# Transformer stack with four attention groups, squared-ReLU MLP and layer norms

A Trainium2 kernel in raw Bass, and a series of changes to it. Each change is traced through the code, then its result is given.

The sync engine streams weight chunks into `raw`. The scalar engine rounds each two-row-block unit to a float32r high part, the vector engine subtracts to get the low part, and the tensor engine multiplies both against transposed activations in `act_a` or `act_b`, accumulating in the four banks of `pw`. The four banks of `pa` hold transposes and attention work: `turn_x` transposes pieces of the residual `y` there, `take_x` copies out the high part and `take_x_lo` the low part. GpSimd builds the masks and the position bias, scales `y` and adds nearly all of the layer-norm offset. Every engine runs one unrolled instruction stream, and only semaphore counts such as `xt_ps`, `a_hi`, `a_ready`, `hi_ready`, `lo_ready` and `unit_free` order one stream against another.

## The inputs

The reference program's inputs, by name, type and shape:

~~~text
x: float32 [1, 256, 2048]
w_in: float32 [2, 2048, 8336]
w_out: float32 [2, 2048, 2048]
lam_vecs: float32 [2, 4, 128]
a_norm_g: float32 [2, 256]
b_norm_g: float32 [2, 512]
c_norm_g: float32 [2, 512]
idx_k_norm_g: float32 [2, 128]
idx_k_norm_b: float32 [2, 128]
ln1_g: float32 [2, 2048]
ln1_b: float32 [2, 2048]
w_up: float32 [2, 2048, 8192]
w_down: float32 [2, 8192, 2048]
ln2_g: float32 [2, 2048]
ln2_b: float32 [2, 2048]
rel_bias: float32 [32, 8]
~~~

## The kernel

This version passes the check below. Parts that the changes do not touch are left out, as marked.

~~~python
import math
from contextlib import ExitStack
import concourse.bass as bass
import numpy as np
from concourse import mybir
F32 = mybir.dt.float32
F32R = mybir.dt.float32r
ALU = mybir.AluOpType
ACT = mybir.ActivationFunctionType
AX_X = mybir.AxisListType.X
P = 128
LN_EPS = 1e-5
RMS_EPS = 1e-5
NEG_INF = -1e30
TAKEN = -3e38
N_BUCKETS = 32
MAX_DISTANCE = 128
IDX_HEADS = 16
TOPK_CAP = 256
COLS = 512
PAIR = 2
RING = 4
WARM = 20
AHEAD = 2
def bucket_of(dist):
    half = N_BUCKETS // 2
    if dist < half:
        return max(dist, 0)
    f = np.float32
    large = half + int(f(np.log(f(dist) / f(half))) / f(math.log(MAX_DISTANCE / half)) * f(N_BUCKETS - half))
    return min(large, N_BUCKETS - 1)
def build(nc, x, w_in, w_out, lam_vecs, a_norm_g, b_norm_g, c_norm_g, idx_k_norm_g, idx_k_norm_b,
          ln1_g, ln1_b, w_up, w_down, ln2_g, ln2_b, rel_bias, out):
    _, SEQ, D = x.shape
    DEPTH, _, N_IN = w_in.shape
    D_FF = w_up.shape[2]
    HD = lam_vecs.shape[2]
    N_BIAS = rel_bias.shape[1]
    A_HEADS = D // 2 // (2 * HD)
    TOP_K = min(TOPK_CAP, SEQ // 4)
    SCALE = HD ** -0.5
    IDX_SCALE = IDX_HEADS ** -0.5 * HD ** -0.5
    ALPHA = (2 * DEPTH) ** 0.25
    LAM_INIT = [0.8 - 0.6 * math.exp(-0.3 * layer) for layer in range(DEPTH)]
    KT = D // P
    UNITS = KT // PAIR
    TT = SEQ // P
    HC = COLS // P
    LOAD = 4
    LOADS = KT // LOAD
# ... lines 51 to 53 left out
    A_Q, A_K, A_V, B_Q, B_K, B_V, C_Q, C_K, C_V, I_Q, I_K, I_W, END = at_
    assert END == N_IN
    KW = END - I_K
    IDX_CHUNKS = IDX_HEADS // HC
    KINDS = ["C", "A", "A", "B"]
    G = len(KINDS)
    MIX_ROWS = [3 * D // 4 // P, 0, D // 4 // P, D // 2 // P]
    PROJ = [("token", C_V, COLS), ("token", I_K, KW)] + [("feature", I_Q + i * COLS, COLS) for i in range(IDX_CHUNKS)]
    IKW, IDX0 = 1, 2
    QCH, KCH, VCH = [], [], []
# ... lines 64 to 70 left out
    SOFT = [KCH[g] + 1 for g in range(G)]
    N_PROJ = len(PROJ)
    N_OUT = D // COLS
    OUT0 = N_PROJ
    MLP0 = OUT0 + N_OUT
    QUARTERS = D_FF // D
    UPS = D // COLS
    Q_CHUNKS = UPS + N_OUT
    NC = MLP0 + QUARTERS * Q_CHUNKS
    LAST_OUT, LAST_DOWN = MLP0 - 1, NC - 1
    DOWN_LAST0 = NC - N_OUT
    ALL = DEPTH * NC
    KIND, WIDTH = [], []
# ... lines 84 to 88 left out
    CLOSING = [c % NC in (LAST_OUT, LAST_DOWN) for c in range(ALL)]
    OPENING = [c > 0 and c % NC in (0, MLP0) for c in range(ALL)]
# ... lines 91 to 99 left out
    FEATS = [sum(k == "feature" for k in KIND[:c]) for c in range(ALL)]
    UPS_BEFORE = [sum(KIND[d] == "feature" and d % NC >= MLP0 for d in range(c)) for c in range(ALL)]
    HID_L = QUARTERS * KT - (HC - TT)
    N_SOFT = (G - 1) * TT
    def x_count(e, t, j):
        return 2 * LOADS * e + (TT * j + t if e == 0 else LOADS * t + j) + 1
    def norm_count(n, t, j):
        return 2 * LOADS * n + LOADS * t + j + 1
    def hidden_count(layer, quarter, k):
        n = k + 1 if quarter > 0 else TT if k < HC else TT + k - HC + 1
        return layer * HID_L + (quarter * KT - (HC - TT) if quarter > 0 else 0) + n
    with ExitStack() as ctx:
        def sb(name, shape, dt=F32):
            return ctx.enter_context(nc.sbuf_tensor(name, shape, dt))
        def sem(name):
            return ctx.enter_context(nc.semaphore(name))
# ... lines 116 to 154 left out
        pw = ctx.enter_context(nc.psum_tensor("pw", [P, HC, COLS], F32))
        pa = ctx.enter_context(nc.psum_tensor("pa", [P, HC, COLS], F32))
        skew = nc.dram_tensor("skew", [P * N_BIAS, 3 * P], F32, kind="Internal").ap()
# ... lines 158 to 171 left out
        lam_products = work[:, 3072:3072 + 2 * HD].rearrange("p (m d) -> p m d", d=HD)
        hidden = k_t
        hidden_rows = v_r
        vec = work[:, 0:3072].rearrange("p (h j) -> p h j", h=N_BIAS)
        x_landed = [sem(f"x_landed{j}") for j in range(LOADS)]
        landed = [sem(f"landed{s}") for s in range(LOADS)]
        hi_ready = sem("hi_ready")
        lo_ready = sem("lo_ready")
        unit_free = sem("unit_free")
        bank_full = [sem(f"bank_full{b}") for b in range(HC)]
        bank_free = [sem(f"bank_free{b}") for b in range(HC)]
        half_copied = sem("half_copied")
        x_ready = sem("x_ready")
# ... lines 185 to 189 left out
        mix_ready = sem("mix_ready")
        rows_relu = sem("rows_relu")
        ht_ps = sem("ht_ps")
        hid_ready = sem("hid_ready")
        b_hi = sem("b_hi")
        b_ready = sem("b_ready")
        y_scaled = sem("y_scaled")
        kidx_var = sem("kidx_var")
        kidx_seed = sem("kidx_seed")
        kidx_ready = sem("kidx_ready")
        kidx_ps = sem("kidx_ps")
        kidx_sb = sem("kidx_sb")
        idx_ps = sem("idx_ps")
# ... lines 203 to 241 left out
        N_CONSTS = 4
# ... lines 243 to 245 left out
            def did(self, ins):
                ins.then_inc(self.sem, 1)
                self.n += 1
# ... lines 249 to 262 left out
        def before_unit(c, u):
            if CLOSING[c]:
                if u < RING:
                    return (c - N_OUT if c % NC == LAST_OUT else c - N_OUT, UNITS - 1)
                return c - 1, u
            if OPENING[c] and u >= RING:
                return c - 1, UNITS - 1
            if u >= RING:
                return c, u - RING
            return c - 1, u if c > 0 and OPENING[c - 1] else u + RING
# ... lines 273 to 275 left out
        def _(sp):
# ... lines 277 to 280 left out
            def load(c, s, src):
                if c > 0:
                    sp.wait_ge(lo_ready, (c - 1) * UNITS + LOAD // PAIR * (s + 1))
                nc.sync.dma_start(raw[:, LOAD * s:LOAD * (s + 1), 0:WIDTH[c]], src).then_inc(landed[s], 16)
            def load_gains(layer):
                if layer > 0:
                    sp.wait_ge(rows_ready, TT * G * layer)
                for dst, src in ((g_a, a_norm_g), (g_b, b_norm_g), (g_c, c_norm_g), (g_ik, idx_k_norm_g), (b_ik, idx_k_norm_b)):
                    nc.sync.dma_start(dst, src[layer:layer + 1, :].broadcast_to([P, src.shape[1]])).then_inc(gains_landed, 16)
                nc.sync.dma_start(lam_in, lam_vecs.rearrange("l m d -> l (m d)")[layer:layer + 1, :].broadcast_to([P, 4 * HD])) \
                    .then_inc(lam_landed, 16)
            for layer in range(DEPTH):
                for c, (_, col, width) in enumerate(PROJ):
                    for s in range(LOADS):
                        if layer == 0 and c == 0:
                            nc.sync.dma_start(y[:, :, s * COLS:(s + 1) * COLS], x_v[:, :, s * COLS:(s + 1) * COLS]) \
                                .then_inc(x_landed[s], 16)
                        load(layer * NC + c, s, in_v[layer, :, LOAD * s:LOAD * (s + 1), col:col + width])
                    if layer == 0 and c == IKW:
                        load_gains(0)
                for n in range(N_OUT):
                    for s in range(LOADS):
                        k = MIX_ROWS[s]
# ... lines 304 to 313 left out
            for t in range(TT):
                for j in range(LOADS):
                    cols = slice(j * COLS, (j + 1) * COLS)
                    sp.wait_ge(out_ready[t][j], 1)
                    nc.sync.dma_start(out_x[:, t, cols], y[:, t, cols]).then_inc(stored, 16)
            sp.wait_ge(stored, 16 * LOADS * TT)
        @block.gpsimd
        def _(pool):
            n_step = 0
            def mask(dst, cols, compare, base, mult, step_, fill, init):
                nonlocal n_step
                nc.gpsimd.memset(dst, init).then_inc(pool_step, 1)
                n_step += 1
                pool.wait_ge(pool_step, n_step)
                return nc.gpsimd.affine_select(out=dst, in_=dst, compare_op=compare, fill=fill, base=base,
                                               pattern=[[step_, cols]], channel_multiplier=mult)
            mask(ident[:], P, ALU.is_equal, 0, 1, -1, 0.0, 1.0).then_inc(consts, 1)
            mask(later[:], P, ALU.is_gt, 0, 1, -1, 0.0, 1.0).then_inc(consts, 1)
            mask(below[:], P, ALU.is_gt, 0, -1, 1, 0.0, 1.0).then_inc(consts, 1)
            mask(causal[:], SEQ, ALU.is_ge, P, 1, -1, NEG_INF, 0.0).then_inc(consts, 1)
            table = score[:, 0:N_BUCKETS * N_BIAS]
            nc.gpsimd.dma_start(table, rel_bias.rearrange("(o b) h -> o (b h)", o=1).broadcast_to([P, N_BUCKETS * N_BIAS])) \
                .then_inc(setup_dma, 16)
            pool.wait_ge(setup_dma, 16)
            table_v = table.rearrange("p (b h) -> p h b", h=N_BIAS)
            by_j = [bucket_of(SEQ - 1 - j) for j in range(3 * P)]
# ... lines 340 to 346 left out
            n_step += 1
            pool.wait_ge(pool_step, n_step)
            nc.gpsimd.dma_start(skew.rearrange("(p h) j -> p h j", p=P), vec).then_inc(setup_dma, 16)
            pool.wait_ge(setup_dma, 32)
            nc.gpsimd.dma_start(bias[:], bass.AP(tensor=skew.tensor, offset=P - 1,
                                                 ap=[[N_BIAS * 3 * P - 1, P], [3 * P, N_BIAS], [1, SEQ]])).then_inc(setup_dma, 16)
            pool.wait_ge(setup_dma, 48)
            nc.gpsimd.affine_select(out=bias[:], in_=bias[:], compare_op=ALU.is_ge, fill=NEG_INF, base=P,
                                    pattern=[[0, N_BIAS], [-1, SEQ]], channel_multiplier=1).then_inc(bias_ready, 1)
            def load_ln(layer, g, b):
                for dst, src in ((ln_g, g), (ln_b, b)):
                    nc.gpsimd.dma_start(dst, src[layer:layer + 1, :].broadcast_to([P, D])).then_inc(ln_landed, 16)
            def scale_y(e, t):
                pool.wait_ge(xt_ps, x_count(e, t, LOADS - 1))
                nc.gpsimd.tensor_scalar(y[:, t, :], y[:, t, :], ALPHA, 1.0, ALU.mult, ALU.mult).then_inc(y_scaled, 1)
            def add_offset(n, t, j, done):
                pool.wait_ge(gained, norm_count(n, t, j))
                cols = slice(j * COLS, (j + 1) * COLS)
                nc.gpsimd.tensor_tensor(y[:, t, cols], y[:, t, cols], ln_b[:, cols], ALU.add).then_inc(done, 1)
            for t in range(TT):
                scale_y(0, t)
            for layer in range(DEPTH):
                pool.wait_ge(mix_ready, TT * G * (layer + 1))
                load_ln(layer, ln1_g, ln1_b)
                pool.wait_ge(ln_landed, 64 * layer + 32)
                for t in range(TT):
                    for j in range(LOADS):
                        add_offset(2 * layer, t, j, x_ready)
                    scale_y(2 * layer + 1, t)
                pool.wait_ge(x_ready, norm_count(2 * layer, TT - 1, LOADS - 1))
                load_ln(layer, ln2_g, ln2_b)
                pool.wait_ge(ln_landed, 64 * layer + 64)
                for t in range(TT):
                    for j in range(LOADS):
                        if layer + 1 < DEPTH:
                            add_offset(2 * layer + 1, t, j, x_ready)
                        elif t == 0 or j % 2 == 0:
                            add_offset(2 * layer + 1, t, j, out_ready[t][j])
                    if layer + 1 < DEPTH:
                        scale_y(2 * layer + 2, t)
        @block.tensor
        def _(pe):
            def wait_bank(c, b):
                if USES[c][b] > 0:
                    pe.wait_ge(bank_free[b], USES[c][b])
            def feature_unit(c, u):
                hi, lo = unit_hi(c, u), unit_lo(c, u)
                pe.wait_ge(lo_ready, c * UNITS + u + 1)
                for n, b in enumerate(BANKS[c]):
                    if u == 0:
                        wait_bank(c, b)
                    cols = slice(n * P, (n + 1) * P)
                    for i in range(PAIR):
                        k = PAIR * u + i
                        nc.tensor.matmul(pw[:, b, :], hi[:, i, cols], act_a[:, k].rearrange("p a t -> p (a t)"),
                                         start=(k == 0), stop=False)
                    for i in range(PAIR):
                        k = PAIR * u + i
                        last = nc.tensor.matmul(pw[:, b, SEQ:2 * SEQ], lo[:, i, cols], act_a[:, k, 0, :],
                                                start=False, stop=(k == KT - 1))
                    if u == UNITS - 1:
                        last.then_inc(bank_full[b], 1)
                if u < UNITS - 1:
                    last.then_inc(unit_free, 1)
            def token_tile(c, u, t, src):
                hi, lo, width, b = unit_hi(c, u), unit_lo(c, u), WIDTH[c], BANKS[c][t]
                if u == 0:
                    wait_bank(c, b)
                for i in range(PAIR):
                    k = PAIR * u + i
                    x_hi, x_lo = src[:, k, 0, t * P:(t + 1) * P], src[:, k, 1, t * P:(t + 1) * P]
                    nc.tensor.matmul(pw[:, b, 0:width], x_hi, hi[:, i, :], start=(k == 0), stop=False)
                    nc.tensor.matmul(pw[:, b, 0:width], x_hi, lo[:, i, :], start=False, stop=False)
                    last = nc.tensor.matmul(pw[:, b, 0:width], x_lo, hi[:, i, :], start=False, stop=(k == KT - 1))
                if u == UNITS - 1:
                    last.then_inc(bank_full[b], 1)
                elif t == TT - 1:
                    last.then_inc(unit_free, 1)
            def token_unit(c, u, src):
                pe.wait_ge(lo_ready, c * UNITS + u + 1)
                for t in range(TT):
                    token_tile(c, u, t, src)
            def turn_x(e, t, j):
                slot = j
                if e == 0:
                    pe.wait_ge(x_landed[j], 16)
                    n = TT * j + t
                    slot = n % HC
                    if n >= HC:
                        pe.wait_ge(a_ready, n - HC + 1)
                else:
                    pe.wait_ge(x_ready, norm_count(e - 1, t, j))
                    if t > 0:
                        pe.wait_ge(a_ready, x_count(e, t - 1, j))
                for i in range(HC):
                    last = nc.tensor.transpose(pa[:, slot, i * P:(i + 1) * P],
                                               y[:, t, (HC * j + i) * P:(HC * j + i + 1) * P], ident[:])
                last.then_inc(xt_ps, 1)
# ... lines 445 to 452 left out
            def turn_k_idx(layer):
                pe.wait_ge(kidx_ready, layer + 1)
                for t in range(TT):
                    last = nc.tensor.transpose(pa[:, 3, t * P:(t + 1) * P], ikw[:, t, 0:HD], ident[:])
                last.then_inc(kidx_ps, 1)
# ... lines 458 to 531 left out
            def turn_rows(layer, g):
                for t in range(TT):
                    pe.wait_ge(rows_ready, TT * (G * layer + g) + t + 1)
                    for i in range(HC):
                        last = nc.tensor.transpose(pa[:, 2 + t, i * P:(i + 1) * P], rows[:, t, i * P:(i + 1) * P], ident[:])
                    last.then_inc(ot_ps, 1)
            def close_block(c, e):
                for t in range(TT):
                    for u in range(UNITS):
                        if t == 0:
                            pe.wait_ge(lo_ready, c * UNITS + u + 1)
                        token_tile(c, u, t, act_b)
                        if t > 0 and e < 2 * DEPTH and u >= UNITS - 3:
                            turn_x(e, 0, u - (UNITS - 3))
            def open_block(c, e):
                for t in range(TT):
                    for u in range(UNITS):
                        if t == 0:
                            pe.wait_ge(lo_ready, c * UNITS + u + 1)
                        if u % 2 == 0:
                            pe.wait_ge(a_ready, x_count(e, t, u // 2))
                        token_tile(c, u, t, act_a)
                        if t == 0:
# ... lines 555 to 562 left out
            def mixer(layer):
                for lc in range(MLP0):
                    c = layer * NC + lc
                    if OPENING[c]:
                        open_block(c, 2 * layer)
                        continue
                    if CLOSING[c]:
                        close_block(c, 2 * layer + 1)
                        continue
                    for u in range(UNITS):
                        if c == 0 and u % 2 == 0:
                            pe.wait_ge(a_ready, u + 2)
                        if lc == OUT0 and u % 2 == 0:
                            pe.wait_ge(mix_ready, TT * G * layer + u + 2)
                        if KIND[c] == "feature":
                            feature_unit(c, u)
                        else:
                            token_unit(c, u, act_a if lc < OUT0 else act_b)
                        if c == 0 and u < 2:
                            for t in range(TT):
                                turn_x(0, t, u + 2)
                        if (lc, u) == (IKW + 1, 4):
                            turn_k_idx(layer)
                        if IDX0 < lc <= IDX0 + IDX_CHUNKS and u == 1:
                            index_logits(layer, lc - 1 - IDX0)
                        for g in range(G):
                            v = SOFT[g]
                            if (lc, u) == (v + 1, 0) and KINDS[g] != "B":
                                turn_probs(layer, g)
                            if (lc, u) == (v + 1, 2):
                                attend(layer, g)
                            if (lc, u) == (v + 1, 4):
                                turn_rows(layer, g)
                            if (lc, u) == (v, 1):
                                scores(layer, g)
                            if KINDS[g] == "B" and (lc, u) == (v, 6):
                                log_after(layer)
            def mlp(layer):
                for quarter in range(QUARTERS):
                    for j in range(Q_CHUNKS):
                        c = layer * NC + MLP0 + quarter * Q_CHUNKS + j
                        if OPENING[c]:
                            open_block(c, 2 * layer + 1)
                            continue
                        if CLOSING[c]:
                            close_block(c, 2 * layer + 2)
                            continue
                        for u in range(UNITS):
                            if j < UPS:
                                feature_unit(c, u)
                                if (quarter, j, u) == (0, 1, 1):
                                    turn_hidden(layer, 1)
                                continue
                            if j == UPS:
                                pe.wait_ge(b_ready, hidden_count(layer, quarter, PAIR * u + 1))
                            token_unit(c, u, act_b)
            pe.wait_ge(ones_set, 1)
            for _ in range(WARM):
                nc.tensor.matmul(pa[:, HC - 1, 0:P], ones[:], ones[:], start=True, stop=True)
            pe.wait_ge(consts, N_CONSTS)
            for j in range(2):
                for t in range(TT):
                    turn_x(0, t, j)
            for layer in range(DEPTH):
                mixer(layer)
                mlp(layer)
        @block.scalar
        def _(act):
            steps = Steps(act, act_step)
            nc.scalar.preload_act_table_set("natural_log_exp_and_others")
            def split_hi(c, u):
                if u % (LOAD // PAIR) == 0:
                    act.wait_ge(landed[u * PAIR // LOAD], 16 * (c + 1))
                before, v = before_unit(c, u)
                if before >= 0 and v < UNITS - 1:
                    act.wait_ge(unit_free, before * (UNITS - 1) + v + 1)
                elif before >= 0:
                    b = BANKS[before][-1]
                    act.wait_ge(bank_full[b], USES[before][b] + 1)
                nc.scalar.activation(unit_hi(c, u), raw[:, PAIR * u:PAIR * (u + 1), 0:WIDTH[c]], ACT.Copy) \
                    .then_inc(hi_ready, 1)
            def copy_halves(c):
                for n, b in enumerate(BANKS[c]):
                    act.wait_ge(bank_full[b], USES[c][b] + 1)
                    nc.scalar.activation(half[:, n, :], pw[:, b, SEQ:2 * SEQ], ACT.Copy).then_inc(half_copied, 1)
            def hidden_hi(c):
                k0 = HC * ((c % NC - MLP0) % Q_CHUNKS)
                for n in range(HC):
                    act.wait_ge(hid_ready, HC * UPS_BEFORE[c] + n + 1)
                    nc.scalar.activation(act_b[:, k0 + n, 0, :], hidden[:, n, :], ACT.Copy).then_inc(b_hi, 1)
            def turned_hidden_hi(layer, t):
                act.wait_ge(ht_ps, TT * layer + t + 1)
                nc.scalar.activation(act_b[:, 0:HC, 0, t * P:(t + 1) * P], pa[:, t, :].rearrange("p (i t) -> p i t", i=HC),
                                     ACT.Copy).then_inc(b_hi, 1)
            def take_x(e, t, j):
                act.wait_ge(xt_ps, x_count(e, t, j))
                slot = (TT * j + t) % HC if e == 0 else j
                nc.scalar.activation(act_a[:, HC * j:HC * (j + 1), 0, t * P:(t + 1) * P],
                                     pa[:, slot, :].rearrange("p (i t) -> p i t", i=HC), ACT.Copy).then_inc(a_hi, 1)
# ... lines 662 to 665 left out
            def index_relu(layer, i):
                for t in range(TT):
                    n = TT * (IDX_CHUNKS * layer + i) + t + 1
                    act.wait_ge(idx_ps, n)
                    if i > 0:
                        act.wait_ge(idx_added, n - TT)
                    lo, hi = (0, 1) if t == 0 else (1, 3)
                    nc.scalar.activation(s_all[:, lo * COLS:hi * COLS], pa[:, lo:hi, :].rearrange("p b n -> p (b n)"), ACT.Relu) \
                        .then_inc(idx_relu, 1)
            def exps(layer, g, t):
                act.wait_ge(logits_ready, N_SOFT * layer + TT * g + t + 1)
                s = (S0, S1)[t]
                for h in range(HC):
# ... lines 679 to 716 left out
            def take_rows(layer, g):
                for t in range(TT):
                    act.wait_ge(ot_ps, TT * (G * layer + g) + t + 1)
                    nc.scalar.activation(act_b[:, HC * g:HC * (g + 1), 0, t * P:(t + 1) * P],
                                         pa[:, 2 + t, :].rearrange("p (i t) -> p i t", i=HC), ACT.Copy).then_inc(mix_hi, 1)
            def norm_seed(n, t):
                act.wait_ge(var_ready, TT * n + t + 1)
                power(seed[:, t:t + 1], seed_ln[:, t:t + 1], mv[:, t, 1:2], 1.0).then_inc(ln_seed, 1)
            def centre(n, t, j):
                act.wait_ge(rstd_ready, TT * n + t + 1)
                piece = y[:, t, j * COLS:(j + 1) * COLS]
                nc.scalar.activation(piece, piece, ACT.Identity, bias=nmr[:, t:t + 1], scale=rstd[:, t:t + 1]) \
                    .then_inc(centred, 1)
            def close_block(c, n):
                for u in range(UNITS):
                    split_hi(c, u)
                norm_seed(n, 0)
                for j in range(LOADS):
                    centre(n, 0, j)
# ... lines 736 to 755 left out
            def mixer(layer):
                for lc in range(MLP0):
                    c = layer * NC + lc
                    if OPENING[c]:
                        open_block(c, 2 * layer - 1)
                        continue
                    if CLOSING[c]:
                        close_block(c, 2 * layer)
                        continue
                    for u in range(UNITS):
                        if c == 0 and u < LOADS:
                            for t in range(TT):
                                take_x(0, t, u)
                        split_hi(c, u)
                        if OPENING[c - 1] and u < 2:
                            take_x(2 * layer, 1, 2 + u)
                        if u == AHEAD - 1 and lc > 0 and KIND[c - 1] == "feature":
                            copy_halves(c - 1)
                        if (lc, u) == (IKW + 1, 4):
                            act.wait_ge(kidx_var, layer + 1)
                            power(seed[:, 0:TT], seed_ln[:, 0:TT], mv[:, :, 1], 1.0).then_inc(kidx_seed, 1)
                        if (lc, u) == (IDX0 + 1, 0):
                            act.wait_ge(kidx_ps, layer + 1)
                            nc.scalar.activation(k_idx_t[:], pa[:, 3, 0:SEQ], ACT.Copy).then_inc(kidx_sb, 1)
                        if (lc, u) == (IDX0 + 1, 1):
                            act.wait_ge(lam_sum, layer + 1)
                            nc.scalar.activation(lam[:], lam[:], ACT.Exp).then_inc(lam_exp, 1)
                        if IDX0 < lc <= IDX0 + IDX_CHUNKS and u == 5:
                            if c == IDX0 + 1:
                                act.wait_ge(bias_ready, 1)
                            index_relu(layer, lc - 1 - IDX0)
                        for g in range(G):
                            v = SOFT[g]
                            if (lc, u) == (v + 1, 4) and KINDS[g] != "B":
                                copy_probs(layer, g)
                            if (lc, u) == (v + 1, 1) and KINDS[g] == "B":
                                stick_exp(layer)
                            if (lc, u) == (v + 1, 6):
                                square_sums(layer, g)
                            if (lc, u) == (v + 2, 0):
                                take_rows(layer, g)
                            if KINDS[g] != "B":
                                if (lc, u) == (v, 6):
                                    exps(layer, g, 0)
                                if (lc, u) == (v, 7):
                                    exps(layer, g, 1)
                            else:
                                if (lc, u) == (v, 5):
                                    stick_abs(layer)
                                if (lc, u) == (v, 6):
                                    stick_log1p(layer)
            def mlp(layer):
                for j in range(QUARTERS * Q_CHUNKS):
                    c = layer * NC + MLP0 + j
                    if OPENING[c]:
                        open_block(c, 2 * layer)
                        continue
                    if CLOSING[c]:
                        close_block(c, 2 * layer + 1)
                        continue
                    for u in range(UNITS):
                        split_hi(c, u)
                        if j == 1 and u < 2:
                            take_x(2 * layer + 1, 1, 2 + u)
                        if (j, u) == (1, 3):
                            turned_hidden_hi(layer, 0)
                        if (j, u) == (1, 5):
                            turned_hidden_hi(layer, 1)
                        if u == AHEAD - 1 and KIND[c - 1] == "feature":
                            copy_halves(c - 1)
                            hidden_hi(c - 1)
            for layer in range(DEPTH):
                mixer(layer)
                mlp(layer)
            n = 2 * DEPTH - 1
            norm_seed(n, 1)
            for j in range(LOADS):
                centre(n, 1, j)
        @block.vector
        def _(dve):
            steps = Steps(dve, dve_step)
            V = nc.vector
            def did(ins):
                steps.did(ins)
            def split_lo(c, u):
                dve.wait_ge(hi_ready, c * UNITS + u + 1)
                V.tensor_tensor(unit_lo(c, u), raw[:, PAIR * u:PAIR * (u + 1), 0:WIDTH[c]],
                                unit_hi(c, u).bitcast(F32), ALU.subtract).then_inc(lo_ready, 1)
            def full(c, b):
                dve.wait_ge(bank_full[b], USES[c][b] + 1)
            def add_halves(c, dst):
                for n, b in enumerate(BANKS[c]):
                    dve.wait_ge(half_copied, HC * FEATS[c] + n + 1)
                    V.tensor_tensor(dst[:, n, :], pw[:, b, 0:SEQ], half[:, n, :], ALU.add).then_inc(bank_free[b], 1)
            def take_values(c, t):
                b = BANKS[c][t]
                full(c, b)
                V.tensor_copy(v_r[:, t, :], pw[:, b, :]).then_inc(bank_free[b], 1)
            def take_hidden(c):
                k0 = HC * ((c % NC - MLP0) % Q_CHUNKS)
                layer, quarter = c // NC, (c % NC - MLP0) // Q_CHUNKS
                for n, b in enumerate(BANKS[c]):
                    dve.wait_ge(half_copied, HC * FEATS[c] + n + 1)
                    V.tensor_tensor(hidden[:, n, :], pw[:, b, 0:SEQ], half[:, n, :], ALU.add).then_inc(bank_free[b], 1)
                    dve.wait_ge(bank_free[b], USES[c][b] + 1)
                    V.scalar_tensor_tensor(out=hidden[:, n, :], in0=hidden[:, n, :], scalar=0.0, in1=hidden[:, n, :],
                                           op0=ALU.max, op1=ALU.mult).then_inc(hid_ready, 1)
                for n in range(HC):
                    k = k0 + n
                    dve.wait_ge(b_hi, hidden_count(layer, quarter, k))
                    V.tensor_tensor(act_b[:, k, 1, :], hidden[:, n, :], act_b[:, k, 0, :].bitcast(F32), ALU.subtract) \
                        .then_inc(b_ready, 1)
            def take_hidden_rows(c, t):
# ... lines 869 to 871 left out
                steps.wait()
                V.tensor_tensor(hidden_rows[:, t, :], hidden_rows[:, t, :], pw[:, b, :], ALU.mult).then_inc(bank_free[b], 1)
                dve.wait_ge(bank_free[b], USES[c][b] + 1)
                dve.sem_inc(rows_relu, 1)
            def turned_hidden_lo(layer, t):
                dve.wait_ge(b_hi, HID_L * layer + t + 1)
                V.tensor_tensor(act_b[:, 0:HC, 1, t * P:(t + 1) * P], pa[:, t, :].rearrange("p (i t) -> p i t", i=HC),
                                act_b[:, 0:HC, 0, t * P:(t + 1) * P].bitcast(F32), ALU.subtract).then_inc(b_ready, 1)
            def add_to_y(c, n, t, with_stats):
                b = BANKS[c][t]
                full(c, b)
                piece = y[:, t, n * COLS:(n + 1) * COLS]
                V.tensor_tensor(piece, piece, pw[:, b, :], ALU.add).then_inc(bank_free[b], 1)
                if with_stats:
                    dve.wait_ge(bank_free[b], USES[c][b] + 1)
                    did(V.bn_stats(stats[:, t, n, :], piece))
            def take_x_lo(e, t, j):
                dve.wait_ge(a_hi, x_count(e, t, j))
                slot = (TT * j + t) % HC if e == 0 else j
                V.tensor_tensor(act_a[:, HC * j:HC * (j + 1), 1, t * P:(t + 1) * P],
                                pa[:, slot, :].rearrange("p (i t) -> p i t", i=HC),
                                act_a[:, HC * j:HC * (j + 1), 0, t * P:(t + 1) * P].bitcast(F32), ALU.subtract) \
                    .then_inc(a_ready, 1)
# ... lines 895 to 904 left out
            def aggregate(t):
                steps.wait()
                V.bn_aggr(mv[:, t, :], stats[:, t, :, :].rearrange("p a b -> p (a b)")).then_inc(var_ready, 1)
            def scales(n, t):
                dve.wait_ge(ln_seed, TT * n + t + 1)
                refine(t, t + 1, mv[:, t, 1:2], 1.0, LN_EPS)
                V.scalar_tensor_tensor(out=nmr[:, t:t + 1], in0=mv[:, t, 0:1], scalar=-1.0, in1=rstd[:, t:t + 1],
                                       op0=ALU.mult, op1=ALU.mult).then_inc(rstd_ready, 1)
            def gain(n, t, j):
                cols = slice(j * COLS, (j + 1) * COLS)
                dve.wait_ge(ln_landed, 32 * (n + 1))
                dve.wait_ge(centred, norm_count(n, t, j))
                V.tensor_tensor(y[:, t, cols], y[:, t, cols], ln_g[:, cols], ALU.mult).then_inc(gained, 1)
            def last_offset(n, t, j):
                cols = slice(j * COLS, (j + 1) * COLS)
                dve.wait_ge(gained, norm_count(n, t, j))
                V.tensor_tensor(y[:, t, cols], y[:, t, cols], ln_b[:, cols], ALU.add).then_inc(out_ready[t][j], 1)
            def lambda_sums(layer):
                dve.wait_ge(lam_landed, 16 * (layer + 1))
                did(V.tensor_tensor(lam_products, lam_pairs[:, :, 0, :], lam_pairs[:, :, 1, :], ALU.mult))
                steps.wait()
                V.tensor_reduce(lam[:], lam_products, AX_X, ALU.add).then_inc(lam_sum, 1)
            def lambda_value(layer):
                dve.wait_ge(lam_exp, layer + 1)
                did(V.tensor_scalar(neg_lam[:], lam[:, 1:2], lam[:, 0:1], neg_init[:, layer:layer + 1],
                                    ALU.subtract, ALU.add))
            def take_ikw(c):
                for t in range(TT):
                    b = BANKS[c][t]
                    full(c, b)
                    V.tensor_copy(ikw[:, t, :], pw[:, b, 0:KW]).then_inc(bank_free[b], 1)
                    dve.wait_ge(bank_free[b], USES[c][b] + 1)
                    did(V.bn_stats(stats[:, t, 0, :], ikw[:, t, 0:HD]))
                steps.wait()
# ... lines 939 to 1076 left out
            def close_block(c, n):
                for u in range(RING):
                    split_lo(c, u)
                for t in range(TT):
                    add_to_y(c - 1, N_OUT - 2, t, True)
                for u in range(RING, UNITS):
                    split_lo(c, u)
                add_to_y(c, N_OUT - 1, 0, True)
                aggregate(0)
                scales(n, 0)
                for j in range(LOADS):
                    gain(n, 0, j)
# ... lines 1089 to 1110 left out
            def mixer(layer):
                for lc in range(MLP0):
                    c = layer * NC + lc
                    if OPENING[c]:
                        open_block(c, 2 * layer - 1)
                        continue
                    if CLOSING[c]:
                        close_block(c, 2 * layer)
                        continue
                    for u in range(UNITS):
                        if c == 0 and u < LOADS:
                            for t in range(TT):
                                take_x_lo(0, t, u)
                        split_lo(c, u)
                        if OPENING[c - 1] and u < 2:
                            take_x_lo(2 * layer, 1, 2 + u)
                        if (lc, u) == (OUT0, 1):
                            stick_log_a(layer)
                        if u == AHEAD - 1 and lc > 0:
                            if lc - 1 == IKW:
                                take_ikw(c - 1)
                            elif KIND[c - 1] == "feature":
                                add_halves(c - 1, k_t if lc - 1 in KCH else q_t)
                            elif lc - 1 < OUT0:
                                for t in range(TT):
                                    take_values(c - 1, t)
                            else:
                                if lc - 1 == OUT0:
                                    dve.wait_ge(y_scaled, TT * (2 * layer + 1))
                                for t in range(TT):
                                    add_to_y(c - 1, lc - 1 - OUT0, t, True)
                        if (lc, u) == (IKW + 1, 5):
                            norm_k_idx(layer)
                        if (lc, u) == (IKW + 1, 6):
                            lambda_sums(layer)
# ... lines 1146 to 1179 left out
            def mlp(layer):
                for j in range(QUARTERS * Q_CHUNKS):
                    c = layer * NC + MLP0 + j
                    if OPENING[c]:
                        open_block(c, 2 * layer)
                        continue
                    if CLOSING[c]:
                        close_block(c, 2 * layer + 1)
                        continue
                    for u in range(UNITS):
                        split_lo(c, u)
                        if j == 1:
                            if u < 2:
                                take_x_lo(2 * layer + 1, 1, 2 + u)
                            if u == 2:
                                take_hidden_rows(c - 1, 0)
                            if u == 3:
                                take_hidden_rows(c - 1, 1)
                                turned_hidden_lo(layer, 0)
                            if u == 5:
                                turned_hidden_lo(layer, 1)
                        elif u == AHEAD - 1 and KIND[c - 1] == "feature":
                            take_hidden(c - 1)
                        elif u == AHEAD - 1:
                            n = j % Q_CHUNKS - 1 - UPS if j % Q_CHUNKS else N_OUT - 1
                            if j == UPS + 1:
                                dve.wait_ge(y_scaled, TT * (2 * layer + 2))
                            for t in range(TT):
                                add_to_y(c - 1, n, t, j > (QUARTERS - 1) * Q_CHUNKS + UPS)
            V.memset(ones[:], 1.0).then_inc(ones_set, 1)
            did(V.memset(eps[:], LN_EPS))
            for layer in range(DEPTH):
                did(V.memset(one_less[:, layer:layer + 1], 1.0 - LAM_INIT[layer]))
                did(V.memset(neg_init[:, layer:layer + 1], -LAM_INIT[layer]))
            steps.wait()
            dve.wait_ge(consts, N_CONSTS)
            for layer in range(DEPTH):
                mixer(layer)
                mlp(layer)
            n = 2 * DEPTH - 1
            add_to_y(ALL - 1, N_OUT - 1, 1, True)
            aggregate(1)
            scales(n, 1)
            for j in range(LOADS):
                gain(n, 1, j)
                if j % 2 == 1:
                    last_offset(n, 1, j)
_INS = ['x', 'w_in', 'w_out', 'lam_vecs', 'a_norm_g', 'b_norm_g', 'c_norm_g', 'idx_k_norm_g', 'idx_k_norm_b',
        'ln1_g', 'ln1_b', 'w_up', 'w_down', 'ln2_g', 'ln2_b', 'rel_bias']
def kernel(**inputs):
    import numpy as _np
    import concourse.bacc as _bacc
    from concourse import mybir as _mybir
# ... lines 1233 to 1235 left out
    for name in _INS:
        a = _np.ascontiguousarray(inputs[name])
        arrays[f"in_{name}_dram"] = a
        args.append(nc.dram_tensor(f"in_{name}_dram", a.shape, _mybir.dt.from_np(a.dtype), kind="ExternalInput").ap())
    shape = inputs['x'].shape
    args.append(nc.dram_tensor("out_0_dram", shape, _mybir.dt.from_np(_np.dtype('float32')), kind="ExternalOutput").ap())
# ... lines 1242 to 1245 left out
~~~

## The check

Each version is built for the chip and then run in the instruction-level simulator with its race detector on. The run must end, and the outputs must be finite and agree with the reference within bounds. A version can fail by a data race (a PSUM bank conflict among them), a semaphore race, a deadlock, NaN or inf, wrong values, a read of memory that it has not written, or a refusal by the build. The simulator fills memory that was never written with NaN and refuses most reads of bytes that still belong to an earlier tile.

## Change 1, to the kernel above

~~~diff
--- before.py
+++ after.py
@@ -20,7 +20,7 @@
 COLS = 512
 PAIR = 2
 RING = 4
-WARM = 20
+WARM = 9
 AHEAD = 2
 def bucket_of(dist):
     half = N_BUCKETS // 2
@@ -175,6 +175,7 @@
         vec = work[:, 0:3072].rearrange("p (h j) -> p h j", h=N_BIAS)
         x_landed = [sem(f"x_landed{j}") for j in range(LOADS)]
         landed = [sem(f"landed{s}") for s in range(LOADS)]
+        first_landed = [sem(f"first_landed{u}") for u in range(UNITS)]
         hi_ready = sem("hi_ready")
         lo_ready = sem("lo_ready")
         unit_free = sem("unit_free")
@@ -289,12 +290,18 @@
                     nc.sync.dma_start(dst, src[layer:layer + 1, :].broadcast_to([P, src.shape[1]])).then_inc(gains_landed, 16)
                 nc.sync.dma_start(lam_in, lam_vecs.rearrange("l m d -> l (m d)")[layer:layer + 1, :].broadcast_to([P, 4 * HD])) \
                     .then_inc(lam_landed, 16)
+            _, col0, width0 = PROJ[0]
+            for u in range(UNITS):
+                if u % 2 == 0:
+                    cols = slice(u // 2 * COLS, (u // 2 + 1) * COLS)
+                    nc.sync.dma_start(y[:, :, cols], x_v[:, :, cols]).then_inc(x_landed[u // 2], 16)
+                ks = slice(PAIR * u, PAIR * (u + 1))
+                nc.sync.dma_start(raw[:, ks, :], in_v[0, :, ks, col0:col0 + width0]).then_inc(first_landed[u], 16)
             for layer in range(DEPTH):
                 for c, (_, col, width) in enumerate(PROJ):
                     for s in range(LOADS):
                         if layer == 0 and c == 0:
-                            nc.sync.dma_start(y[:, :, s * COLS:(s + 1) * COLS], x_v[:, :, s * COLS:(s + 1) * COLS]) \
-                                .then_inc(x_landed[s], 16)
+                            continue
                         load(layer * NC + c, s, in_v[layer, :, LOAD * s:LOAD * (s + 1), col:col + width])
                     if layer == 0 and c == IKW:
                         load_gains(0)
@@ -576,11 +583,17 @@
                             pe.wait_ge(mix_ready, TT * G * layer + u + 2)
                         if KIND[c] == "feature":
                             feature_unit(c, u)
+                        elif c == 0:
+                            pe.wait_ge(lo_ready, u + 1)
+                            for t in range(TT):
+                                token_tile(c, u, t, act_a)
+                                if u == 0:
+                                    turn_x(0, t, 1)
                         else:
                             token_unit(c, u, act_a if lc < OUT0 else act_b)
-                        if c == 0 and u < 2:
+                        if c == 0 and u in (2, 4):
                             for t in range(TT):
-                                turn_x(0, t, u + 2)
+                                turn_x(0, t, 1 + u // 2)
                         if (lc, u) == (IKW + 1, 4):
                             turn_k_idx(layer)
                         if IDX0 < lc <= IDX0 + IDX_CHUNKS and u == 1:
@@ -616,13 +629,15 @@
                             if j == UPS:
                                 pe.wait_ge(b_ready, hidden_count(layer, quarter, PAIR * u + 1))
                             token_unit(c, u, act_b)
+            def warm(n):
+                for _ in range(n):
+                    nc.tensor.matmul(pa[:, HC - 1, 0:P], ones[:], ones[:], start=True, stop=True)
             pe.wait_ge(ones_set, 1)
-            for _ in range(WARM):
-                nc.tensor.matmul(pa[:, HC - 1, 0:P], ones[:], ones[:], start=True, stop=True)
-            pe.wait_ge(consts, N_CONSTS)
-            for j in range(2):
-                for t in range(TT):
-                    turn_x(0, t, j)
+            warm(WARM)
+            pe.wait_ge(consts, 1)
+            for t in range(TT):
+                turn_x(0, t, 0)
+            warm(WARM)
             for layer in range(DEPTH):
                 mixer(layer)
                 mlp(layer)
@@ -631,8 +646,10 @@
             steps = Steps(act, act_step)
             nc.scalar.preload_act_table_set("natural_log_exp_and_others")
             def split_hi(c, u):
-                if u % (LOAD // PAIR) == 0:
-                    act.wait_ge(landed[u * PAIR // LOAD], 16 * (c + 1))
+                if c == 0:
+                    act.wait_ge(first_landed[u], 16)
+                elif u % (LOAD // PAIR) == 0:
+                    act.wait_ge(landed[u * PAIR // LOAD], 16 * c)
                 before, v = before_unit(c, u)
                 if before >= 0 and v < UNITS - 1:
                     act.wait_ge(unit_free, before * (UNITS - 1) + v + 1)
@@ -763,10 +780,13 @@
                         close_block(c, 2 * layer)
                         continue
                     for u in range(UNITS):
-                        if c == 0 and u < LOADS:
+                        if c == 0 and u == 0:
                             for t in range(TT):
-                                take_x(0, t, u)
+                                take_x(0, t, 0)
                         split_hi(c, u)
+                        if c == 0 and u in (1, 3, 5):
+                            for t in range(TT):
+                                take_x(0, t, (u + 1) // 2)
                         if OPENING[c - 1] and u < 2:
                             take_x(2 * layer, 1, 2 + u)
                         if u == AHEAD - 1 and lc > 0 and KIND[c - 1] == "feature":
~~~

The first chunk's loads move ahead of the layer loop with `first_landed` semaphores, the warm-up is split, and `turn_x` and `take_x` for the first block are issued later among its units. Two things are to be checked: whether the tensor, scalar and vector orders around `turn_x`, `take_x_lo` and `split_lo` form no cycle of waits, and whether `split_hi`'s `landed` thresholds match the increments made by `load`.

With two tiles per group, the tensor engine makes `xt_ps` 1 and 2 in its prologue (group 0) and 3 and 4 inside unit 0 (group 1). Counts 5 and 6 (group 2) come only after unit 2's tiles, which stand behind `pe.wait_ge(lo_ready, u + 1)` with u = 2. The scalar engine reaches `take_x(0, 0, 2)` after `split_hi(0, 3)` and awaits `xt_ps` 5. The vector engine keeps `if c == 0 and u < LOADS:`, so `take_x_lo(0, 0, 2)` precedes `split_lo(0, 2)` and awaits `a_hi` 5.

These waits form a circle. PE stands with `lo_ready` at 2 and needs 3. The third `split_lo` is behind the vector engine's wait, with `a_hi` at 4. The fifth `a_hi` is behind the scalar engine's wait, with `xt_ps` at 4. The fifth `xt_ps` is behind PE's wait.

The `landed` thresholds agree with `load`: `continue` removes chunk 0's increment of 16 on each slice, so chunk c brings the count to `16 * c`. All three engines stop inside chunk 0 regardless.

Verdict: it deadlocks.

Result: the version deadlocked.

~~~text
DeadlockException: Deadlock detected!
simulate(): machine quiescent with 45 timeline(s) still parked — deadlock:
  core 0 I-1155: parked on DeviceAcquire { device: Engine { engine: PE, component: WAIT_STAGE }, role: OTHER, parts: DeviceParts { mask: 65535, mode: 0 } }
  core 0 I-1155: parked on SemWait { wait: SyncWait { sync_type: semaphore, id: 117, ant_name: Some("lo_ready"), wait_mode: sem_ge_imm, wait_value: Some(3), wait_reg: None }, receive_overhead_ns: 29 }
  core 0 I-1156: parked on DeviceAcquire { device: Engine { engine: PE, component: WAIT_STAGE }, role: OTHER, parts: DeviceParts { mask: 65535, mode: 0 } }
  core 0 I-1157: parked on DeviceAcquire { device: Engine { engine: PE, component: WAIT_STAGE }, role: OTHER, parts: DeviceParts { mask: 65535, mode: 0 } }
[cut]
~~~

## Change 2, to the kernel above

~~~diff
--- before.py
+++ after.py
@@ -1118,10 +1118,13 @@
                         close_block(c, 2 * layer)
                         continue
                     for u in range(UNITS):
-                        if c == 0 and u < LOADS:
+                        if c == 0 and u == 0:
                             for t in range(TT):
-                                take_x_lo(0, t, u)
+                                take_x_lo(0, t, 0)
                         split_lo(c, u)
+                        if c == 0 and u in (1, 3, 5):
+                            for t in range(TT):
+                                take_x_lo(0, t, (u + 1) // 2)
                         if OPENING[c - 1] and u < 2:
                             take_x_lo(2 * layer, 1, 2 + u)
                         if (lc, u) == (OUT0, 1):
~~~

On the vector engine, the first chunk's `take_x_lo` calls for the last three column groups move from before `split_lo` of units 1 to 3 to after `split_lo` of units 1, 3 and 5. Two things are to be checked: whether the engines' waits on `lo_ready`, `a_hi` and `a_ready` can always be met in the new order, and whether each `pa` slot is read before `turn_x` refills it.

The tensor engine turns groups 0 and 1 in its prologue (`xt_ps` 1 to 4), group 2 after unit 0 and group 3 after unit 1. The scalar engine takes group u before `split_hi(0, u)` for u below 4. Unit 0 needs `a_ready` 2 and `lo_ready` 1, unit 1 needs `lo_ready` 2, and the vector engine makes these before any later group. Its group 1 raises `a_ready` to 4 ahead of `split_lo(0, 2)`, which releases the turns of group 3 and so `hi_ready` 4 for `split_lo(0, 3)`. Units 2, 4 and 6 need `a_ready` 4, 6 and 8, made ahead of `lo_ready` 3, 5 and 7. `split_hi` of units 4 to 7 needs `unit_free` 1 to 4, from units 0 to 3. No wait points back.

Piece n = `TT * j + t` uses slot n % 4, and `pe.wait_ge(a_ready, n - HC + 1)` holds pieces 4 to 7 for counts 1 to 4. The increments still come in piece order. Each `take_x_lo` awaited `a_hi` for its own piece, so both readers have left a slot before its refill.

Verdict: it passes the check.

Result: the version passed the check.

## Change 3, on top of change 2

~~~diff
--- before.py
+++ after.py
@@ -20,7 +20,7 @@
 COLS = 512
 PAIR = 2
 RING = 4
-WARM = 20
+WARM = 9
 AHEAD = 2
 def bucket_of(dist):
     half = N_BUCKETS // 2
@@ -175,6 +175,7 @@
         vec = work[:, 0:3072].rearrange("p (h j) -> p h j", h=N_BIAS)
         x_landed = [sem(f"x_landed{j}") for j in range(LOADS)]
         landed = [sem(f"landed{s}") for s in range(LOADS)]
+        first_landed = [sem(f"first_landed{u}") for u in range(UNITS)]
         hi_ready = sem("hi_ready")
         lo_ready = sem("lo_ready")
         unit_free = sem("unit_free")
@@ -289,12 +290,18 @@
                     nc.sync.dma_start(dst, src[layer:layer + 1, :].broadcast_to([P, src.shape[1]])).then_inc(gains_landed, 16)
                 nc.sync.dma_start(lam_in, lam_vecs.rearrange("l m d -> l (m d)")[layer:layer + 1, :].broadcast_to([P, 4 * HD])) \
                     .then_inc(lam_landed, 16)
+            _, col0, width0 = PROJ[0]
+            for u in range(UNITS):
+                if u % 2 == 0:
+                    cols = slice(u // 2 * COLS, (u // 2 + 1) * COLS)
+                    nc.sync.dma_start(y[:, :, cols], x_v[:, :, cols]).then_inc(x_landed[u // 2], 16)
+                ks = slice(PAIR * u, PAIR * (u + 1))
+                nc.sync.dma_start(raw[:, ks, :], in_v[0, :, ks, col0:col0 + width0]).then_inc(first_landed[u], 16)
             for layer in range(DEPTH):
                 for c, (_, col, width) in enumerate(PROJ):
                     for s in range(LOADS):
                         if layer == 0 and c == 0:
-                            nc.sync.dma_start(y[:, :, s * COLS:(s + 1) * COLS], x_v[:, :, s * COLS:(s + 1) * COLS]) \
-                                .then_inc(x_landed[s], 16)
+                            continue
                         load(layer * NC + c, s, in_v[layer, :, LOAD * s:LOAD * (s + 1), col:col + width])
                     if layer == 0 and c == IKW:
                         load_gains(0)
@@ -576,11 +583,17 @@
                             pe.wait_ge(mix_ready, TT * G * layer + u + 2)
                         if KIND[c] == "feature":
                             feature_unit(c, u)
+                        elif c == 0:
+                            pe.wait_ge(lo_ready, u + 1)
+                            for t in range(TT):
+                                token_tile(c, u, t, act_a)
+                                if u == 0:
+                                    turn_x(0, t, 1)
                         else:
                             token_unit(c, u, act_a if lc < OUT0 else act_b)
-                        if c == 0 and u < 2:
+                        if c == 0 and u in (2, 4):
                             for t in range(TT):
-                                turn_x(0, t, u + 2)
+                                turn_x(0, t, 1 + u // 2)
                         if (lc, u) == (IKW + 1, 4):
                             turn_k_idx(layer)
                         if IDX0 < lc <= IDX0 + IDX_CHUNKS and u == 1:
@@ -616,13 +629,15 @@
                             if j == UPS:
                                 pe.wait_ge(b_ready, hidden_count(layer, quarter, PAIR * u + 1))
                             token_unit(c, u, act_b)
+            def warm(n):
+                for _ in range(n):
+                    nc.tensor.matmul(pa[:, HC - 1, 0:P], ones[:], ones[:], start=True, stop=True)
             pe.wait_ge(ones_set, 1)
-            for _ in range(WARM):
-                nc.tensor.matmul(pa[:, HC - 1, 0:P], ones[:], ones[:], start=True, stop=True)
-            pe.wait_ge(consts, N_CONSTS)
-            for j in range(2):
-                for t in range(TT):
-                    turn_x(0, t, j)
+            warm(WARM)
+            pe.wait_ge(consts, 1)
+            for t in range(TT):
+                turn_x(0, t, 0)
+            warm(WARM)
             for layer in range(DEPTH):
                 mixer(layer)
                 mlp(layer)
@@ -631,8 +646,10 @@
             steps = Steps(act, act_step)
             nc.scalar.preload_act_table_set("natural_log_exp_and_others")
             def split_hi(c, u):
-                if u % (LOAD // PAIR) == 0:
-                    act.wait_ge(landed[u * PAIR // LOAD], 16 * (c + 1))
+                if c == 0:
+                    act.wait_ge(first_landed[u], 16)
+                elif u % (LOAD // PAIR) == 0:
+                    act.wait_ge(landed[u * PAIR // LOAD], 16 * c)
                 before, v = before_unit(c, u)
                 if before >= 0 and v < UNITS - 1:
                     act.wait_ge(unit_free, before * (UNITS - 1) + v + 1)
@@ -763,10 +780,13 @@
                         close_block(c, 2 * layer)
                         continue
                     for u in range(UNITS):
-                        if c == 0 and u < LOADS:
+                        if c == 0 and u == 0:
                             for t in range(TT):
-                                take_x(0, t, u)
+                                take_x(0, t, 0)
                         split_hi(c, u)
+                        if c == 0 and u in (1, 3, 5):
+                            for t in range(TT):
+                                take_x(0, t, (u + 1) // 2)
                         if OPENING[c - 1] and u < 2:
                             take_x(2 * layer, 1, 2 + u)
                         if u == AHEAD - 1 and lc > 0 and KIND[c - 1] == "feature":
~~~

The first chunk gets its own interleaved loads and `first_landed` semaphores, the warm-up is split around the first `turn_x` calls, and later `turn_x` and `take_x` calls are spread over the units. Two things are to be checked: whether the waits among `turn_x`, `take_x`, `take_x_lo` and `split_lo` contain no cycle, and whether `16 * c` on `landed` implies that chunk `c` is in `raw`.

The tensor engine makes `xt_ps` 1 and 2 in the prologue, 3 and 4 in unit 0, 5 and 6 after unit 2, and 7 and 8 after unit 4. Scalar and vector engines share one order: group 0, units 0 and 1, group 1, units 2 and 3, group 2, units 4 and 5, group 3. Unit 0 needs `a_ready` 2 and `lo_ready` 1, both made with no group but 0 turned. Unit 2 needs `a_ready` 4 and `lo_ready` 3, which need `xt_ps` 4. Unit 4 needs 6 and 5, which need `xt_ps` 6 and `unit_free` 1. Unit 6 needs 8 and 7, which need `xt_ps` 8 and `unit_free` 3. Every need is met by the prologue or an earlier unit, so there is no cycle.

Chunk 0 waits on `first_landed[u]`, one DMA and 16 counts per unit. `continue` keeps `load` from running for chunk 0, so the c-th increment of `landed[s]` belongs to chunk c. `load` first awaits `lo_ready` for that slice of chunk c - 1. The old data has then been read, and a single load per semaphore is in flight, so `16 * c` means chunk c has landed.

Verdict: it passes the check.

Result: the version passed the check.

## Change 4, on top of change 3

~~~diff
--- before.py
+++ after.py
@@ -301,7 +301,8 @@
                 for c, (_, col, width) in enumerate(PROJ):
                     for s in range(LOADS):
                         if layer == 0 and c == 0:
-                            continue
+                            nc.sync.dma_start(y[:, :, s * COLS:(s + 1) * COLS], x_v[:, :, s * COLS:(s + 1) * COLS]) \
+                                .then_inc(x_landed[s], 16)
                         load(layer * NC + c, s, in_v[layer, :, LOAD * s:LOAD * (s + 1), col:col + width])
                     if layer == 0 and c == IKW:
                         load_gains(0)
~~~

In the layer loop, the first chunk's `continue` is replaced by a `dma_start` of `x_v` into `y`, after which `load` also runs for that chunk. Two things are to be checked: whether `split_hi`'s wait for `16 * c` on `landed` still means that chunk `c` is in `raw`, and whether every DMA write to `y` is ordered against `turn_x` and `scale_y`.

In the version it starts from, `continue` kept chunk 0 from incrementing `landed`, so the c-th increment belonged to chunk c. Now `load` runs for chunk 0 as well; its only wait is under `if c > 0:`, so it issues at once and adds 16. Chunk 1's `act.wait_ge(landed[u * PAIR // LOAD], 16 * c)` is then met by chunk 0's second copy and no longer shows that chunk 1 is in `raw`.

The block ahead of the layer loop already issues the four DMAs into `y`, each adding 16 to its `x_landed`. `turn_x(0, 0, 0)` waits for 16 and transposes columns of `y`. The new `dma_start` writes those columns again, and no `sp.wait_ge` stands before it, so nothing from PE orders the write after the read. Nothing orders it against `scale_y` either, whose `ALPHA` products it could overwrite with unscaled `x`.

The `y` race is met before the `landed` fault: for s = 0 this DMA precedes `load` in SP's stream, and chunk 1's splits come later still.

Verdict: it fails with a data race.

Result: the version failed with a data race.

~~~text
RaceCondition: Single-core race (core 0)
WRITE(y) without proper synchronization with prior op READ(y) which is PE instruction #10, but this WRITE is only synchronized with PE instructions through #0. The current op is SDMA packets on HWDGE queue of SP (qSPDynamicHW) engines 0,1,2,3,4,5,6,7,8,9,10,11,12,13,14,15 (#12 on engine 0).
Prior Instruction I-1106 :  PE Matmult wait:S[x_landed0]>=16 out=[dt.float32@pa_set:[[2048, 128], [1, 128]]] in=[dt.float32@ident_set:[[128, 128], [1, 128]], dt.float32@y_set:[[4096, 128], [1, 128]]] start_tensor_calc=True stop_tensor_calc=True is_transpose=True tile_size=(128, 128) tile_position=(0, 0) 
[cut]
~~~

## Change 5, to the kernel above

~~~diff
--- before.py
+++ after.py
@@ -616,13 +616,15 @@
                             if j == UPS:
                                 pe.wait_ge(b_ready, hidden_count(layer, quarter, PAIR * u + 1))
                             token_unit(c, u, act_b)
+            def warm(n):
+                for _ in range(n):
+                    nc.tensor.matmul(pa[:, HC - 1, 0:P], ones[:], ones[:], start=True, stop=True)
             pe.wait_ge(ones_set, 1)
-            for _ in range(WARM):
-                nc.tensor.matmul(pa[:, HC - 1, 0:P], ones[:], ones[:], start=True, stop=True)
-            pe.wait_ge(consts, N_CONSTS)
-            for j in range(2):
-                for t in range(TT):
-                    turn_x(0, t, j)
+            warm(WARM)
+            pe.wait_ge(consts, 1)
+            for t in range(TT):
+                turn_x(0, t, 0)
+            warm(WARM)
             for layer in range(DEPTH):
                 mixer(layer)
                 mlp(layer)
~~~

The tensor engine's prologue now runs `warm(WARM)` twice, waits for one count of `consts`, and calls `turn_x` for column group 0 alone between the two warm-ups. Two things are to be checked: whether every column group is still turned so that `take_x` gets the `xt_ps` counts it awaits, and whether one count of `consts` covers all that the tensor engine reads without another wait.

The prologue now turns group 0 alone and makes `xt_ps` 1 and 2. In the mixer, chunk 0 still calls `turn_x(0, t, u + 2)` for u of 0 and 1, which are groups 2 and 3. No call turns group 1 for e = 0. After unit 0, which needs only `a_ready` 2 and `lo_ready` 1, group 2 writes slots 0 and 1 and raises `xt_ps` to 3 and 4.

`take_x(0, 0, 1)` awaits `x_count(0, 0, 1)` = 3, so group 2's first turn releases it. Its slot is (2 * 1 + 0) % 4 = 2, and it reads all 512 columns of `pa[:, slot, :]`. The warm-up writes only `pa[:, HC - 1, 0:P]`, slot 3, so slot 2 has never been written. Only six of the eight counts are ever made, but this read comes before the scalar engine's own wait for 7.

One count of `consts` does suffice. It comes from the mask that builds `ident`, the only mask the prologue's transposes read. Unit 0 then waits on `lo_ready`, which the vector engine makes only after `dve.wait_ge(consts, N_CONSTS)`.

Verdict: it reads memory that it has not written, or goes out of bounds.

Result: the version read memory that it had not written, or went out of bounds.

~~~text
RuntimeError: Attempt to read data for psum tensor pa (id: 2) accessed memory that's uninitialized
~~~

## Change 6, on top of change 3

~~~diff
--- before.py
+++ after.py
@@ -194,7 +194,6 @@
         hid_ready = sem("hid_ready")
         b_hi = sem("b_hi")
         b_ready = sem("b_ready")
-        y_scaled = sem("y_scaled")
         kidx_var = sem("kidx_var")
         kidx_seed = sem("kidx_seed")
         kidx_ready = sem("kidx_ready")
@@ -363,15 +362,10 @@
             def load_ln(layer, g, b):
                 for dst, src in ((ln_g, g), (ln_b, b)):
                     nc.gpsimd.dma_start(dst, src[layer:layer + 1, :].broadcast_to([P, D])).then_inc(ln_landed, 16)
-            def scale_y(e, t):
-                pool.wait_ge(xt_ps, x_count(e, t, LOADS - 1))
-                nc.gpsimd.tensor_scalar(y[:, t, :], y[:, t, :], ALPHA, 1.0, ALU.mult, ALU.mult).then_inc(y_scaled, 1)
             def add_offset(n, t, j, done):
                 pool.wait_ge(gained, norm_count(n, t, j))
                 cols = slice(j * COLS, (j + 1) * COLS)
                 nc.gpsimd.tensor_tensor(y[:, t, cols], y[:, t, cols], ln_b[:, cols], ALU.add).then_inc(done, 1)
-            for t in range(TT):
-                scale_y(0, t)
             for layer in range(DEPTH):
                 pool.wait_ge(mix_ready, TT * G * (layer + 1))
                 load_ln(layer, ln1_g, ln1_b)
@@ -379,7 +373,6 @@
                 for t in range(TT):
                     for j in range(LOADS):
                         add_offset(2 * layer, t, j, x_ready)
-                    scale_y(2 * layer + 1, t)
                 pool.wait_ge(x_ready, norm_count(2 * layer, TT - 1, LOADS - 1))
                 load_ln(layer, ln2_g, ln2_b)
                 pool.wait_ge(ln_landed, 64 * layer + 64)
@@ -387,10 +380,8 @@
                     for j in range(LOADS):
                         if layer + 1 < DEPTH:
                             add_offset(2 * layer + 1, t, j, x_ready)
-                        elif t == 0 or j % 2 == 0:
+                        elif t == 0:
                             add_offset(2 * layer + 1, t, j, out_ready[t][j])
-                    if layer + 1 < DEPTH:
-                        scale_y(2 * layer + 2, t)
         @block.tensor
         def _(pe):
             def wait_bank(c, b):
@@ -849,8 +840,6 @@
                 mlp(layer)
             n = 2 * DEPTH - 1
             norm_seed(n, 1)
-            for j in range(LOADS):
-                centre(n, 1, j)
         @block.vector
         def _(dve):
             steps = Steps(dve, dve_step)
@@ -898,10 +887,15 @@
                 V.tensor_tensor(act_b[:, 0:HC, 1, t * P:(t + 1) * P], pa[:, t, :].rearrange("p (i t) -> p i t", i=HC),
                                 act_b[:, 0:HC, 0, t * P:(t + 1) * P].bitcast(F32), ALU.subtract).then_inc(b_ready, 1)
             def add_to_y(c, n, t, with_stats):
+                first = c % NC < MLP0 + Q_CHUNKS
                 b = BANKS[c][t]
                 full(c, b)
                 piece = y[:, t, n * COLS:(n + 1) * COLS]
-                V.tensor_tensor(piece, piece, pw[:, b, :], ALU.add).then_inc(bank_free[b], 1)
+                if first:
+                    V.scalar_tensor_tensor(out=piece, in0=piece, scalar=ALPHA, in1=pw[:, b, :], op0=ALU.mult, op1=ALU.add) \
+                        .then_inc(bank_free[b], 1)
+                else:
+                    V.tensor_tensor(piece, piece, pw[:, b, :], ALU.add).then_inc(bank_free[b], 1)
                 if with_stats:
                     dve.wait_ge(bank_free[b], USES[c][b] + 1)
                     did(V.bn_stats(stats[:, t, n, :], piece))
@@ -935,10 +929,16 @@
                 dve.wait_ge(ln_landed, 32 * (n + 1))
                 dve.wait_ge(centred, norm_count(n, t, j))
                 V.tensor_tensor(y[:, t, cols], y[:, t, cols], ln_g[:, cols], ALU.mult).then_inc(gained, 1)
+            def last_gain(n, t, j):
+                cols = slice(j * COLS, (j + 1) * COLS)
+                dve.wait_ge(var_ready, TT * n + t + 1)
+                V.scalar_tensor_tensor(out=y[:, t, cols], in0=y[:, t, cols], scalar=mv[:, t, 0:1], in1=ln_g[:, cols],
+                                       op0=ALU.subtract, op1=ALU.mult).then_inc(gained, 1)
             def last_offset(n, t, j):
                 cols = slice(j * COLS, (j + 1) * COLS)
                 dve.wait_ge(gained, norm_count(n, t, j))
-                V.tensor_tensor(y[:, t, cols], y[:, t, cols], ln_b[:, cols], ALU.add).then_inc(out_ready[t][j], 1)
+                V.scalar_tensor_tensor(out=y[:, t, cols], in0=y[:, t, cols], scalar=rstd[:, t:t + 1], in1=ln_b[:, cols],
+                                       op0=ALU.mult, op1=ALU.add).then_inc(out_ready[t][j], 1)
             def lambda_sums(layer):
                 dve.wait_ge(lam_landed, 16 * (layer + 1))
                 did(V.tensor_tensor(lam_products, lam_pairs[:, :, 0, :], lam_pairs[:, :, 1, :], ALU.mult))
@@ -1158,8 +1158,6 @@
                                 for t in range(TT):
                                     take_values(c - 1, t)
                             else:
-                                if lc - 1 == OUT0:
-                                    dve.wait_ge(y_scaled, TT * (2 * layer + 1))
                                 for t in range(TT):
                                     add_to_y(c - 1, lc - 1 - OUT0, t, True)
                         if (lc, u) == (IKW + 1, 5):
@@ -1225,8 +1223,6 @@
                             take_hidden(c - 1)
                         elif u == AHEAD - 1:
                             n = j % Q_CHUNKS - 1 - UPS if j % Q_CHUNKS else N_OUT - 1
-                            if j == UPS + 1:
-                                dve.wait_ge(y_scaled, TT * (2 * layer + 2))
                             for t in range(TT):
                                 add_to_y(c - 1, n, t, j > (QUARTERS - 1) * Q_CHUNKS + UPS)
             V.memset(ones[:], 1.0).then_inc(ones_set, 1)
@@ -1242,11 +1238,13 @@
             n = 2 * DEPTH - 1
             add_to_y(ALL - 1, N_OUT - 1, 1, True)
             aggregate(1)
+            last_gain(n, 1, 0)
+            last_gain(n, 1, 1)
             scales(n, 1)
             for j in range(LOADS):
-                gain(n, 1, j)
-                if j % 2 == 1:
-                    last_offset(n, 1, j)
+                last_offset(n, 1, j)
+                if j + 2 < LOADS:
+                    last_gain(n, 1, j + 2)
 _INS = ['x', 'w_in', 'w_out', 'lam_vecs', 'a_norm_g', 'b_norm_g', 'c_norm_g', 'idx_k_norm_g', 'idx_k_norm_b',
         'ln1_g', 'ln1_b', 'w_up', 'w_down', 'ln2_g', 'ln2_b', 'rel_bias']
 def kernel(**inputs):
~~~

The `scale_y` pass and `y_scaled` go, `add_to_y` applies `ALPHA` in each sublayer's first accumulation, and the last tile's normalisation moves to `last_gain` and `last_offset` on the vector engine. Two things are to be checked: whether `add_to_y` is ordered after every `turn_x` read and `add_offset` write of its `y` piece, and whether `last_offset` reads `rstd` only after `scales` has completed writing it.

In `mlp`, the vector engine runs `take_x_lo(2 * layer + 1, 1, 2 + u)` at j = 1 and the first `add_to_y` of that sublayer at j = `UPS + 1`. With u = 1 and e = 2 * layer + 1, the former awaits `a_hi` 8(e + 1), and the matching `take_x` awaited `xt_ps` 8(e + 1): all eight pieces have been turned. In the mixer, `take_x_lo(0, 1, 3)`, or `take_x_lo(2 * layer, 1, 2 + u)` in later layers, likewise precedes the out chunks. Each turn with e > 0 awaited `x_ready` from `add_offset`. `first` holds for the out chunks and quarter 0, so each piece is scaled once per sublayer.

`last_gain` awaits `var_ready` 2n + 2, made by `aggregate(1)`, and makes `gained` 8n + 5 to 8n + 8, which `last_offset` awaits piece by piece. In `scales`, the `nmr` line already consumes `rstd` behind `refine` in the version it starts from, which passes the check, so the queue has waited for `rstd` by then; `last_offset` is later on that in-order queue. It makes all four `out_ready[1][j]`, and GpSimd the four for tile 0.

Verdict: it passes the check.

Result: the version passed the check.
